# A change to a kernel

A Trainium2 kernel in Tile. Each change is traced through the code before it is run; then its result is given, and at the end why.

## The inputs

From the reference program:

~~~python
D_MODEL = 1024
BATCH = 1
SEQ = 512
DEPTH = 2
DEC_BATCH = 1
DEC_SEQ = 256
PAST_LEN = 128
HEAD_DIM = 64
N_ATT_HEADS = 8
D_ATT = N_ATT_HEADS * HEAD_DIM
D_CONV = D_MODEL - D_ATT
D_IN = 3 * D_ATT + 2 * D_CONV
CONV_KERNEL = 31
FFN_CONV_KERNEL = 3
D_FF = 2816
DILATED_PATTERNS = ((128, 1), (512, 4), (2048, 16))
N_BUCKETS = 32
REL_MAX_DIST = 1024
EPS = 1e-6
NEG = -1e30
ATT_SCALE = 1.0 / math.sqrt(HEAD_DIM)
kernel_name = "hybrid_dilated_conformer_encoder"
_drawn_inputs = setup_inputs
def setup_inputs(seed: int = 0) -> dict:
    key = jax.random.key(seed)
    ks = jax.random.split(key, 20)
    f32 = jnp.float32
    nrm = lambda k, shape, s: jax.random.normal(k, shape, f32) * s
    return {
        "x_prompt": nrm(ks[0], (BATCH, SEQ, D_MODEL), 1.0),
        "x_sample": nrm(ks[1], (DEC_BATCH, DEC_SEQ, D_MODEL), 1.0),
        "c_prompt": nrm(ks[2], (BATCH, D_MODEL), 1.0),
        "c_sample": nrm(ks[3], (DEC_BATCH, D_MODEL), 1.0),
        "rel_bias": nrm(ks[4], (N_BUCKETS, N_ATT_HEADS), 0.5),
        "norm1_g": 1.0 + nrm(ks[5], (DEPTH, D_MODEL), 0.05),
        "norm2_g": 1.0 + nrm(ks[6], (DEPTH, D_MODEL), 0.05),
        "w_ada": nrm(ks[7], (DEPTH, D_MODEL, 6 * D_MODEL), 0.5 * D_MODEL ** -0.5),
        "b_ada": nrm(ks[8], (DEPTH, 6 * D_MODEL), 0.02),
        "w_in": nrm(ks[9], (DEPTH, D_MODEL, D_IN), D_MODEL ** -0.5),
        "q_norm_g": 1.0 + nrm(ks[10], (DEPTH, HEAD_DIM), 0.05),
        "k_norm_g": 1.0 + nrm(ks[11], (DEPTH, HEAD_DIM), 0.05),
        "conv_dw_w": nrm(ks[12], (DEPTH, CONV_KERNEL, D_CONV), CONV_KERNEL ** -0.5),
        "conv_dw_b": nrm(ks[13], (DEPTH, D_CONV), 0.02),
        "conv_ln_g": 1.0 + nrm(ks[14], (DEPTH, D_CONV), 0.05),
        "conv_ln_b": nrm(ks[15], (DEPTH, D_CONV), 0.02),
        "w_out": nrm(ks[16], (DEPTH, D_MODEL, D_MODEL), D_MODEL ** -0.5),
        "w_up": nrm(ks[17], (DEPTH, D_MODEL, 2 * D_FF), D_MODEL ** -0.5),
        "ffn_dw_w": nrm(ks[18], (DEPTH, FFN_CONV_KERNEL, D_FF), FFN_CONV_KERNEL ** -0.5),
        "w_down": nrm(ks[19], (DEPTH, D_FF, D_MODEL), D_FF ** -0.5),
    }
def setup_inputs(seed=0):
    import zlib
    import numpy as np
    out = dict(_drawn_inputs(seed))
    spreads = {}
    factors = {'rel_bias': 3.025,
     'norm1_g': 4.844,
     'q_norm_g': 8.0,
     'k_norm_g': 8.0,
     'conv_dw_b': 8.0,
     'conv_ln_g': 4.951,
     'conv_ln_b': 8.0}
    for name, (base, spread) in spreads.items():
        noise = np.random.default_rng([zlib.crc32(name.encode()), seed]).standard_normal(out[name].shape)
        drawn = base * np.exp(spread * noise) if base else spread * noise
        out[name] = __import__('jax').numpy.asarray(drawn.astype(out[name].dtype))
    for name, factor in factors.items():
        out[name] = (out[name] * factor).astype(out[name].dtype)
    return out
~~~

## The kernel

This version passes the check below.

~~~python
import heapq
import math
from contextlib import ExitStack
import numpy as np
import concourse.bass as bass
import concourse.tile as tile
from concourse import mybir
from concourse._compat import with_exitstack
from concourse.masks import make_identity
F32 = mybir.dt.float32
F32R = mybir.dt.float32r
AF = mybir.ActivationFunctionType
ALU = mybir.AluOpType
PSUM = bass.MemoryType.PSUM
P = 128
D = 1024
NT = 768
S0, S1 = 512, 256
GROUPS = ((0, S0), (S0, S1))
L = 2
KD = D // P
HD = 64
NH = 8
DFF = 2816
NF = DFF // P
TAPS = 31
PAD = TAPS // 2
OFF1 = S0 + PAD
UPW = NT + 3 * PAD
ACW = NT + PAD
EPS = 1e-6
BIG = 1e30
CHUNKS = (4, 4, 4, 4, 2, 4)
RAW = 6
ACT = 32
AR = 2
PAIRS = 4
ADA_MIX = (2, 20)
ADA_FFN = (2, 56)
LIVE = 5
TABLES = 3
PTS = 3
AHEAD = 0.3
LATE = 0.5
CONV_SLACK = 0.6
SIDE_SLACK = 2.0
class Times:
    def __init__(self):
        self.free = {}
        self.ready = {}
    def of(self, *aps):
        return max([self.ready.get(a.tensor.name, 0.0) for a in aps] or [0.0])
def _width(a):
    return math.prod(list(a.shape)[1:])
class Engine:
    def __init__(self, times, engine, name):
        self.t, self.e, self.name = times, engine, name
        times.free[name] = 0.0
    def cost(self, op, out, ins, kw):
        n = max(_width(out), max([_width(a) for a in ins] or [0]) if op == "tensor_reduce" else 0)
        space = any(a.space == PSUM for a in ins)
        if self.name == "DVE":
            pointer = sum(_width(a) == 1 for a in ins) > 0 and op in ("scalar_tensor_tensor",)
            rate = 0.55 if op in ("tensor_scalar", "tensor_copy", "tensor_scalar_mul") and not space and n >= 64 else 1.042
            return (n * rate + 150 + 65 * pointer + 85 * ("accum_out" in kw)) / 1e3
        if self.name == "ACT":
            fixed = 160 if space else 200
            return (n * 0.833 + fixed + 80 * (not isinstance(kw.get("scale", 1.0), float)) + 190 * ("accum_out" in kw)) / 1e3
        if self.name == "POOL":
            return 2.4 if kw.get("op") == ALU.pow else (n * 2.15 + 200) / 1e3
        return 0.0
    def __getattr__(self, op):
        f = getattr(self.e, op)
        def call(*args, par=1, **kw):
            named = [kw[k] for k in ("out", "accum_out") if isinstance(kw.get(k), bass.AP)]
            ins = [a for k, a in kw.items() if isinstance(a, bass.AP) and k not in ("out", "accum_out")]
            plain = [a for a in args if isinstance(a, bass.AP)]
            outs = named if "out" in kw else plain[:1] + named
            ins += plain if "out" in kw else plain[1:]
            r = f(*args, **kw)
            t = self.t
            start = max(t.free[self.name], t.free["PE"] if self.name != "PE" else 0.0, t.of(*ins))
            if self.name == "PE":
                if op == "transpose":
                    d, late = 0.109, 0.2
                else:
                    m = args[2] if len(args) > 2 else kw["rhs"]
                    n = _width(m)
                    d = (n * 0.4336 + 7 if m.dtype == F32R else max(n * 1.7, 200)) / 1e3 / par
                    late = 0.2
                t.free["PE"] = start + d
                end = start + d + late
            else:
                end = t.free[self.name] = start + self.cost(op, outs[0], ins, kw)
                end += 0.06
            for o in outs:
                t.ready[o.tensor.name] = end
            return r
        return call
class Queue:
    def __init__(self, times, engine, issue):
        self.t, self.e, self.issue = times, engine, issue
    def dma_start(self, out, in_, **kw):
        r = self.e.dma_start(out=out, in_=in_, **kw)
        t = self.t
        size = _width(out) * 4 * (out.shape[0] / 128) / 4096
        start = max(t.free.get("DMA", 0.0), t.free["PE"], t.of(in_))
        t.free["DMA"] = start + 2.6 * size
        t.ready[out.tensor.name] = start + 1.7 + 3.4 * size
        return r
@with_exitstack
def encoder(ctx: ExitStack, tc: tile.TileContext, xT, cT, rel_bias, onehot, nlog, wada, wadaT, wada_g2, bada,
            norm_g, wada0, w_in, qk_g, conv_w, conv_v, w_out, w_up, ffn_w, w_down, yT):
    nc = tc.nc
    ctx.enter_context(tc.manual_schedule())
    times = Times()
    T, V, S, G = (Engine(times, e, n) for e, n in ((nc.tensor, "PE"), (nc.vector, "DVE"), (nc.scalar, "ACT"), (nc.gpsimd, "POOL")))
    Q, QG = Queue(times, nc.sync, 0), Queue(times, nc.gpsimd, 1)
    pool = lambda name, bufs, **k: ctx.enter_context(tc.tile_pool(name=name, bufs=bufs, **k))
    const = pool("const", 1)
    act = pool("act", ACT)
    wraw = pool("wraw", RAW)
    whl = pool("whl", PAIRS)
    att = pool("att", 4)
    small = pool("small", 6)
    psum = pool("psum", 8, space=PSUM)
    dram = pool("dram", 1, space=bass.MemoryType.DRAM)
    def at(name):
        return act.tile([P, NT], F32R, tag="act", name=name)
    def af(name):
        return act.tile([P, NT], F32, tag="act", name=name)
    def wide(name, w):
        return act.tile([P, w], F32, tag="wide", name=name, bufs=5)
    def bank(name):
        return psum.tile([P, 512], F32, tag="ps", name=name)
    busy = [0]
    def tmp(name, held=True):
        busy[0] += held
        return att.tile([P, 512], F32, tag="sp", name=name, bufs=6)
    def st(name, n):
        return small.tile([P, n], F32, tag=f"s{n}", name=name)
    seq = [0]
    due = []
    done = set()
    demand = {}
    side = {"gen": None}
    conv_bg = {"gen": None}
    beat = [0.0]
    def now():
        return times.free["PE"]
    def when(fn, *aps, late=0.0):
        seq[0] += 1
        heapq.heappush(due, (max(times.of(*aps), now()) + late, seq[0], fn))
    def after(dt, fn):
        when(fn, late=dt)
    def run_due():
        while due and due[0][0] <= now() + AHEAD:
            heapq.heappop(due)[2]()
    def slack(name):
        return times.free[name] - now()
    def conv_step(force=False):
        while conv_bg["gen"] is not None and (force or slack("DVE") < CONV_SLACK):
            r = next(conv_bg["gen"], 0)
            if r == 0:
                conv_bg["gen"] = None
            if r < 2 or force:
                return
    def side_step():
        if side["gen"] is not None and next(side["gen"], 0) == 0:
            side["gen"] = None
    def tick(main=True):
        run_due()
        if main:
            feed()
        conv_step()
        if main and side["gen"] is not None and slack("ACT") < SIDE_SLACK and slack("DVE") < SIDE_SLACK:
            side_step()
    def behind(name, fn, lead=0.6):
        after(max(slack(name) - lead, 0.0), fn)
    def wait(*keys):
        for key in keys:
            while key not in done:
                if key in demand:
                    demand.pop(key)()
                    continue
                if side["gen"] is not None and slack("ACT") < SIDE_SLACK and slack("DVE") < SIDE_SLACK:
                    side_step()
                conv_step()
                if due:
                    t, _, fn = heapq.heappop(due)
                    times.free["PE"] = max(now(), t)
                    fn()
                elif side["gen"] is not None:
                    side_step()
                elif conv_bg["gen"] is not None:
                    conv_step(True)
                elif key not in done:
                    raise RuntimeError(f"nothing left to emit for {key}")
    ident = const.tile([P, P], F32, name="ident")
    make_identity(nc, ident)
    ones = const.tile([P, 1], F32, name="ones")
    V.memset(ones, 1.0)
    mhalf = const.tile([P, 16], F32, name="mhalf")
    V.memset(mhalf, -0.5)
    sel = const.tile([P, 2], F32, name="sel")
    V.memset(sel, 0.0)
    for j in range(4):
        for g in range(2):
            V.tensor_copy(sel[32 * j:32 * j + 32, g:g + 1], ident[32 * j:32 * j + 32, 32 * j + g:32 * j + g + 1])
    def load_const(name, src):
        t = const.tile(list(src.shape), F32, name=name)
        Q.dma_start(t, src)
        return t
    c_sb = load_const("c_sb", cT)
    sc = const.tile([P, KD, 32], F32, name="sc")
    V.memset(sc, 0.0)
    S.activation(sc[:, :, 0:2], c_sb, AF.Silu)
    bada_sb = load_const("bada_sb", bada)
    ng_sb = load_const("ng_sb", norm_g)
    qkg_sb = load_const("qkg_sb", qk_g)
    x = [const.tile([P, NT], F32, name=f"x{j}") for j in range(KD)]
    for j in range(KD):
        Q.dma_start(x[j], xT[:, j, :])
    stream = []
    def ada_items(l, kind, js):
        return [("a", l, kind, j, q) for j in js for q in range(2)]
    def layer_items(l):
        mix = [w_in[l, u] for u in range(20)]
        mix += [w_out[l, u] for u in range(8)]
        ff, u0, f = [], 0, 0
        pend = 0
        for n, nk in enumerate(CHUNKS):
            hold = nk if n == len(CHUNKS) - 1 else 1
            for i in range(nk):
                ff += [w_up[l, 2 * f], w_up[l, 2 * f + 1]]
                f += 1
                if i == hold - 1:
                    ff += [w_down[l, u0 + q] for q in range(pend)]
                    u0 += pend
            pend = nk
        ff += [w_down[l, u0 + q] for q in range(pend)]
        return [("w", a) for a in mix], [("w", a) for a in ff]
    def spread(items, extra, first, last):
        out, n = [], 0
        for i, it in enumerate(items):
            out.append(it)
            while n < len(extra) and i >= first + n * (last - first) / len(extra):
                out.append(extra[n])
                n += 1
        return out
    for l in range(L):
        mix, ff = layer_items(l)
        if l == 0:
            mix = spread(mix, ada_items(0, 2, range(KD // 2)) + ada_items(0, 1, range(KD)), *ADA_MIX)
        if l + 1 < L:
            late = [("d", l + 1, 8 * c + j) for c in (1, 0, 2, 4, 3, 5) for j in range(KD)]
            if l == 0:
                late = [("d", 0, 40 + j) for j in range(KD)] + late
            ff = spread(ff, late, *ADA_FFN)
        stream += mix + ff
    raws = [it[1] if it[0] == "w" else wada[it[3] + KD * (it[2] == 2), it[4]] if it[0] == "a" else wada_g2[it[2] - 40] if it[1] == 0 else wadaT[it[1] - 1, it[2]] for it in stream]
    loaded = []
    state = {"item": 0, "live": 0, "n": 0, "fed": 0.0, "hold": True, "freed": 0}
    ready = []
    def load_ahead(limit=RAW):
        while len(loaded) < len(raws) and len(loaded) - state["freed"] < limit:
            r = wraw.tile([P, 8 * P], F32, tag="raw", name=f"raw{len(loaded)}", bufs=RAW + 1)
            Q.dma_start(r, raws[len(loaded)])
            loaded.append(r)
    mod = [const.tile([P, 48, 2], F32, name=f"mod{l}") for l in range(L)]
    A = [const.tile([P, 2, KD, 2], F32, name=f"A{l}") for l in range(L)]
    opened = {}
    def ada_rows(ps, w, k0):
        for k in range(w.shape[1]):
            c = 32 * ((k0 + k) % 4)
            T.matmul(ps[c:c + 32, :256], sc[:, k0 + k, :], w[:, k, :],
                     start=(k0 + k < 4), stop=(k0 + k >= 4), tile_position=(0, c), par=4)
    def ada_columns(l, kind, j, ps):
        r = small.tile([P, 256], F32, tag="ar", name=f"ar{l}{kind}{j}", bufs=AR)
        S.activation(r, ps[:, :256], AF.Copy)
        def second():
            p2 = bank(f"adb{l}{kind}{j}")
            cols = (8 + j, j) if kind == 0 else (32 + j, 24 + j) if kind == 1 else (16 + 2 * j, 17 + 2 * j)
            for i, c in enumerate(cols):
                T.matmul(p2[:, 2 * i:2 * i + 2], r[:, i * P:(i + 1) * P], sel, start=True, stop=True)
            for i, c in enumerate(cols):
                V.tensor_scalar_add(mod[l][:, c, :], p2[:, 2 * i:2 * i + 2], bada_sb[:, l, c:c + 1])
            if kind < 2:
                V.tensor_scalar(A[l][:, kind, j, :], mod[l][:, cols[0], :], 1.0, ng_sb[:, l, kind, j:j + 1],
                                        op0=ALU.add, op1=ALU.mult)
            done.add(("mod", l, kind, j))
        when(second, r)
    def ada(l, kind, j, q, r):
        if q == 0:
            opened[l, kind, j] = bank(f"ada{l}{kind}{j}")
        ps = opened[l, kind, j]
        ada_rows(ps, r.rearrange("p (k n) -> p k n", k=4), 4 * q)
        if q == 1:
            ada_columns(l, kind, j, ps)
    rows = {}
    def condition_rows():
        for g in range(2):
            t = rows[g] = att.tile([P, 1024], F32, tag="PT", name=f"cr{g}", bufs=3)
            for b in range(2):
                p = bank(f"cr{g}{b}")
                for k in range(4):
                    T.transpose(p[:, k * P:(k + 1) * P], sc[:, 4 * b + k, g:g + 1].to_broadcast([P, P]), ident)
                S.activation(t[:, 512 * b:512 * b + 512], p, AF.Copy)
        rows["out"] = att.tile([P, 1024], F32, tag="PT", name="cro", bufs=3)
    def ada_dots(l, t, r):
        if not rows:
            condition_rows()
        for g in range(2):
            V.tensor_tensor_reduce(out=rows["out"], in0=r, in1=rows[g], op0=ALU.mult, op1=ALU.add, scale=1.0,
                                           scalar=0.0, accum_out=mod[l][:, t, g:g + 1])
        if t % 8 == 7:
            c = t // 8
            m = mod[l][:, 8 * c:8 * c + 8, :]
            V.tensor_tensor(m, m, bada_sb[:, l, 8 * c:8 * c + 8].unsqueeze(2).to_broadcast([P, 8, 2]), op=ALU.add)
            if c in (1, 4):
                h = c // 4
                V.scalar_tensor_tensor(A[l][:, h], m, 1.0, ng_sb[:, l, h].unsqueeze(2).to_broadcast([P, KD, 2]),
                                               op0=ALU.add, op1=ALU.mult)
            if c in (0, 3):
                for j in range(KD):
                    done.add(("mod", l, c // 3, j))
    def consume():
        i = state["item"]
        it = stream[i]
        state["item"] += 1
        load_ahead()
        r = loaded[i]
        state["fed"] = now()
        if it[0] != "w":
            (ada if it[0] == "a" else ada_dots)(*it[1:], r)
            state["freed"] += 1
            load_ahead()
            return
        n = state["n"]
        state["n"] += 1
        state["live"] += 1
        hi = whl.tile([P, 8 * P], F32R, tag="hi", name=f"wh{n}")
        lo = wraw.tile([P, 8 * P], F32R, tag="raw", name=f"wl{n}", bufs=RAW + 1)
        S.activation(hi, r, AF.Copy)
        if n < 3:
            (G if n < 2 else V).tensor_tensor(lo, r, hi.bitcast(F32), op=ALU.subtract)
        else:
            S.activation(lo, r, AF.Copy, scale=-1.0)
            QG.dma_start(out=lo, in_=r, accum_op=ALU.add)
        ready.append((hi, lo))
    def feed():
        if not state["hold"] and state["item"] < len(stream) and now() - state["fed"] >= 1.3:
            if stream[state["item"]][0] == "w":
                go = len(ready) < 2 and state["live"] < PAIRS
            else:
                go = slack("DVE") < 1.0 or not ready
            if go:
                consume()
    def unit():
        while not ready:
            consume()
        return ready.pop(0)
    def release(n=1):
        state["live"] -= n
        state["freed"] += n
        load_ahead()
    def kslices(u):
        return [(u[0][:, k * P:(k + 1) * P], u[1][:, k * P:(k + 1) * P]) for k in range(8)]
    def three(ps, wh, wl, xh, xl, first, last):
        T.matmul(ps, wl, xh, start=first, stop=False)
        T.matmul(ps, wh, xl, start=False, stop=False)
        T.matmul(ps, wh, xh, start=False, stop=last)
    def span(g):
        o, w = GROUPS[g]
        return slice(o, o + w)
    def product(units, xs, name, keys=None):
        out = [[], []]
        for g, (o, w) in enumerate(GROUPS):
            pss = [bank(f"{name}_{i}{g}")[:, :w] for i in range(len(units))]
            n = len(units[0])
            for k in range(n):
                if keys:
                    wait((*keys, k, g))
                for ps, u in zip(pss, units):
                    three(ps, *u[k], xs[k][0][:, span(g)], xs[k][1][:, span(g)], k == 0, k == n - 1)
                    tick()
            out[g] = pss
        return [[out[0][i], out[1][i]] for i in range(len(units))]
    def rowcast(r, n, name):
        p = bank(name)
        for i in range(n):
            T.transpose(p[:, i * P:(i + 1) * P], r[:, i:i + 1].to_broadcast([P, P]), ident)
        return p
    def rstd(p, n, scale, name):
        v = st(name + "v", 16)
        V.tensor_scalar(v[:, :n], p, scale, EPS, op0=ALU.mult, op1=ALU.add)
        r = st(name + "r", 16)
        G.tensor_tensor(r[:, :n], v[:, :n], mhalf[:, :n], op=ALU.pow)
        return r
    def square_sums(l, h, g, hs):
        o, w = GROUPS[g]
        n = w // P
        tag = f"{l}{h}{g}"
        held = {}
        def add(j):
            sq = tmp(f"sq{tag}{j}", False)
            S.activation(sq[:, :w], x[j][:, span(g)], AF.Square)
            when(lambda: gather(j, sq), sq)
        def gather(j, sq):
            if j > 0:
                V.tensor_tensor(sq[:, :w], held["sq"][:, :w], sq[:, :w], op=ALU.add)
            held["sq"] = sq
            if j == KD - 1:
                when(sums, sq, late=LATE)
        def sums():
            p = bank(f"ns{tag}")
            for i in range(n):
                T.matmul(p[:, i:i + 1], held["sq"][:, i * P:(i + 1) * P], ones, start=True, stop=True)
            r = rstd(p[:, :n], n, 1.0 / D, f"n{tag}")
            when(lambda: cast(r), r, late=LATE)
        def cast(r):
            rb = rowcast(r, n, f"nb{tag}")
            when(lambda: tile_of(0, rb), rb)
        def tile_of(j, rb):
            if hs[j] is None:
                hs[j] = (at(f"h{l}{h}_{j}h"), at(f"h{l}{h}_{j}l"))
            wait(("mod", l, h, j))
            modulate(l, h, j, (g,), hs[j], (rb[:, :w],), G)
            if j + 1 < KD:
                behind("DVE", lambda: tile_of(j + 1, rb))
        return add
    def modulate(l, h, j, groups, h2, rb, lo_engine):
        parts = []
        for g, r in zip(groups, rb):
            w = GROUPS[g][1]
            t = tmp(f"t{l}{h}{j}{g}", False)[:, :w]
            V.tensor_tensor(t, x[j][:, span(g)], r, op=ALU.mult)
            V.tensor_scalar(t, t, A[l][:, h, j, g:g + 1], mod[l][:, 24 * h + j, g:g + 1], op0=ALU.mult, op1=ALU.add)
            parts.append((t, h2[0][:, span(g)], h2[1][:, span(g)]))
        for t, hi, lo in parts:
            S.activation(hi, t, AF.Copy)
        for t, hi, lo in parts:
            lo_engine.tensor_tensor(lo, t, hi.bitcast(F32), op=ALU.subtract)
        for g in groups:
            done.add(("h", l, h, j, g))
    def accumulate(l, gate, ot, g, ps):
        V.scalar_tensor_tensor(x[ot][:, span(g)], ps, mod[l][:, gate + ot, g:g + 1], x[ot][:, span(g)],
                                       op0=ALU.mult, op1=ALU.add)
    def part(l, gate, xs, name):
        nk = len(xs)
        for q in range(nk):
            u = kslices(unit())
            for i in range(8 // nk):
                ot = q * (8 // nk) + i
                (ps,) = product([u[i * nk:(i + 1) * nk]], xs, f"{name}_{ot}")
                for g in range(2):
                    accumulate(l, gate, ot, g, ps[g])
            release()
    def last_part(l, gate, xs, name, nxt, need=None):
        us = []
        for g, (o, w) in enumerate(GROUPS):
            if need:
                wait((need, g))
            add = nxt and square_sums(*nxt[:2], g, nxt[2])
            for ot in range(KD):
                if g == 0 and ot % 2 == 0:
                    us.append(kslices(unit()))
                ps = bank(f"{name}_{ot}{g}")[:, :w]
                for k in range(4):
                    three(ps, *us[ot // 2][4 * (ot % 2) + k], xs[k - 4][0][:, span(g)], xs[k - 4][1][:, span(g)], k == 0, k == 3)
                    tick()
                accumulate(l, gate, ot, g, ps)
                if nxt:
                    when(lambda add=add, ot=ot: add(ot), x[ot])
                else:
                    Q.dma_start(yT[:, ot, span(g)], x[ot][:, span(g)])
                if g == 1 and ot % 2:
                    release()
    def setup():
        c = {}
        c["qkg"] = qkg_sb
        c["cw"] = load_const("cw_sb", conv_w)
        c["cv"] = load_const("cv_sb", conv_v)
        c["fw"] = load_const("fw_sb", ffn_w)
        qs = const.tile([P, L], F32, name="qs_sb")
        V.tensor_scalar_mul(qs, c["qkg"][:, :, 0], -1.0 / math.sqrt(HD))
        c["qs"] = qs
        return c
    bt = dram.tile([NH, 1024], F32, name="bt")
    def bias_by_distance():
        rb_sb = const.tile([32, NH], F32, name="rb_sb")
        Q.dma_start(rb_sb, rel_bias)
        for b in range(2):
            oh = af(f"oh{b}")
            nl = af(f"nl{b}")
            Q.dma_start(oh[:32, :512], onehot[:, b * 512:(b + 1) * 512])
            Q.dma_start(nl[:NH, :512], nlog[:, b * 512:(b + 1) * 512])
            def half(b=b, oh=oh, nl=nl):
                p = bank(f"bt{b}")
                T.matmul(p[:NH, :], rb_sb, oh[:32, :512], start=True, stop=True)
                V.scalar_tensor_tensor(nl[:NH, :512], p[:NH, :], -1.0, nl[:NH, :512], op0=ALU.mult, op1=ALU.add)
                Q.dma_start(bt[:, b * 512:(b + 1) * 512], nl[:NH, :512])
            after(12.0 + b, half)
    tables = []
    def bias_table(l, h):
        t = att.tile([P, 896], F32, tag="G", name=f"G{l}_{h}", bufs=3)
        a = bt[h:h + 1, :]
        Q.dma_start(t, bass.AP(tensor=a.tensor, offset=a.offset, ap=[[1, P], [1, 896]]))
        tables.append(t)
    def backward(a):
        (ps, pn), (fs, fn) = a.ap
        return bass.AP(tensor=a.tensor, offset=a.offset + fs * (fn - 1), ap=[[ps, pn], [-fs, fn]])
    def mixer(l, K, hs, nxt):
        cat = [None] * KD
        up = [None] * 4
        acc = [None] * 4
        qT = [None] * 4
        kT = [None] * 4
        vt = [None] * 4
        key = ("h", l, 0)
        def gate_tile(i, pv, pg):
            up[i] = wide(f"up{l}_{i}", UPW)
            G.memset(up[i][:, 0:PAD], 0.0)
            G.memset(up[i][:, PAD + S0:OFF1 + PAD], 0.0)
            G.memset(up[i][:, UPW - PAD:UPW], 0.0)
            for g, (o, w) in enumerate(GROUPS):
                sg = tmp(f"sg{l}{i}{g}", False)
                S.activation(sg[:, :w], pg[g], AF.Sigmoid)
                o2 = PAD + (OFF1 if g else 0)
                V.tensor_tensor(up[i][:, o2:o2 + w], pv[g], sg[:, :w], op=ALU.mult)
            done.add(("up", i))
        def conv_taps():
            for i in range(4):
                while ("up", i) not in done:
                    yield 1
                a = acc[i] = wide(f"acc{l}_{i}", ACW)
                V.tensor_scalar(a, up[i][:, 0:ACW], K["cw"][:, l, i, 0:1], K["cv"][:, l, 0, i:i + 1],
                                        op0=ALU.mult, op1=ALU.add)
                yield 2
                for t in range(1, TAPS):
                    V.scalar_tensor_tensor(a, up[i][:, t:t + ACW], K["cw"][:, l, i, t:t + 1], a,
                                           op0=ALU.mult, op1=ALU.add)
                    yield 2
                when(lambda i=i: mean(i), a, late=LATE)
        mu = st(f"mu{l}", 16)
        def mean(i):
            p = bank(f"lm{l}{i}")
            for c in range(6):
                o = c * P if c < 4 else OFF1 + (c - 4) * P
                T.matmul(p[:, c:c + 1], acc[i][:, o:o + P], ones, start=True, stop=True)
            if i == 0:
                V.tensor_scalar_mul(mu[:, :6], p[:, :6], 1.0 / 512)
            else:
                V.scalar_tensor_tensor(mu[:, :6], p[:, :6], 1.0 / 512, mu[:, :6], op0=ALU.mult, op1=ALU.add)
            if i == 3:
                when(lambda: centre(0), mu, late=LATE)
        def centre(g):
            o, w = GROUPS[g]
            o2 = OFF1 if g else 0
            n = w // P
            mb = rowcast(mu[:, 4 * g:4 * g + n], n, f"lb{l}{g}")
            sq = []
            def one(i):
                if i < 4:
                    z = acc[i][:, o2:o2 + w]
                    V.tensor_tensor(z, z, mb[:, :w], op=ALU.subtract)
                    sq.append(tmp(f"ls{l}{g}{i}", False))
                    S.activation(sq[i][:, :w], z, AF.Square)
                if i > 1:
                    V.tensor_tensor(sq[i - 1][:, :w], sq[i - 2][:, :w], sq[i - 1][:, :w], op=ALU.add)
                if i < 4:
                    behind("DVE", lambda: one(i + 1))
                else:
                    when(lambda: variance(g, sq[3]), sq[3], late=LATE)
            one(0)
        def variance(g, sq):
            o, w = GROUPS[g]
            n = w // P
            p2 = bank(f"lv{l}{g}")
            for a in range(n):
                T.matmul(p2[:, a:a + 1], sq[:, a * P:(a + 1) * P], ones, start=True, stop=True)
            r = rstd(p2[:, :n], n, 1.0 / 512, f"lr{l}{g}")
            if g == 0:
                after(0.1, lambda: centre(1))
            when(lambda: scale_shift(g, r), r, late=LATE)
        def scale_shift(g, r):
            if ("att", 3) not in done or g == 1 and ("conv", 0) not in done:
                after(0.8, lambda: scale_shift(g, r))
                return
            o, w = GROUPS[g]
            o2 = OFF1 if g else 0
            rb = rowcast(r, w // P, f"lrb{l}{g}")
            zs = [a[:, o2:o2 + w] for a in acc]
            def one(i):
                if i < 4:
                    if cat[4 + i] is None:
                        cat[4 + i] = (at(f"cch{l}{i}"), at(f"ccl{l}{i}"))
                    z = zs[i]
                    V.tensor_tensor(z, z, rb[:, :w], op=ALU.mult)
                    S.activation(z, z, AF.Silu, scale=K["cv"][:, l, 1, i:i + 1], bias=K["cv"][:, l, 2, i:i + 1])
                    S.activation(cat[4 + i][0][:, span(g)], z, AF.Copy)
                if i > 0:
                    hi, lo = cat[3 + i]
                    V.tensor_tensor(lo[:, span(g)], zs[i - 1], hi[:, span(g)].bitcast(F32), op=ALU.subtract)
                if i < 4:
                    behind("DVE", lambda: one(i + 1))
                else:
                    done.add(("conv", g))
            one(0)
        def tokens(hh, name, evacuate):
            us = [unit() for _ in range(2)]
            us = [(a.rearrange("p (k n) -> p k n", k=4), b.rearrange("p (k n) -> p k n", k=4)) for a, b in us]
            for pr in range(3):
                ps = bank(f"{name}{l}{hh}{pr}")
                for a in range(2):
                    sl = slice((2 * pr + a) * P, (2 * pr + a + 1) * P)
                    for k in range(KD):
                        three(ps[:, a * 256:(a + 1) * 256], hs[k][0][:, sl], hs[k][1][:, sl],
                              us[k // 4][0][:, k % 4, :], us[k // 4][1][:, k % 4, :], k == 0, k == KD - 1)
                        tick()
                evacuate(pr, ps)
            release(2)
        def values(hh):
            for hp in (2 * hh, 2 * hh + 1):
                vt[hp] = af(f"v{l}_{hp}")
            def evacuate(pr, ps):
                for i in range(2):
                    S.activation(vt[2 * hh + i][:, pr * 256:(pr + 1) * 256].rearrange("p (a n) -> p a n", a=2),
                                         ps.rearrange("p (a n) -> p a n", a=2)[:, :, i * P:(i + 1) * P], AF.Copy)
            tokens(hh, "v", evacuate)
            done.add(("v", hh))
        def qk(hh, t):
            dst = (qT, kT)[t]
            for hp in (2 * hh, 2 * hh + 1):
                dst[hp] = af(f"{'qk'[t]}T{l}_{hp}")
            gain = K["qs"][:, l:l + 1] if t == 0 else K["qkg"][:, l, 1:2]
            def evacuate(pr, ps):
                tag = f"{l}{t}{hh}{pr}"
                heads = lambda a: a.rearrange("p (a d) -> p a d", d=HD)
                sq = tmp(f"hq{tag}")
                S.activation(sq, ps, AF.Square)
                def moments():
                    ss = st(f"hs{tag}", 16)
                    V.tensor_reduce(out=ss[:, :8], in_=heads(sq), op=ALU.add, axis=mybir.AxisListType.X)
                    busy[0] -= 1
                    r = rstd(ss[:, :8], 8, 1.0 / HD, f"hr{tag}")
                    when(lambda: scale(r), r)
                def scale(r):
                    qn = tmp(f"hn{tag}")
                    V.tensor_tensor(heads(qn), heads(ps), r[:, :8].unsqueeze(2).to_broadcast([P, 8, HD]), op=ALU.mult)
                    when(lambda: turn(qn), qn, late=LATE)
                def turn(qn):
                    pt = bank(f"hb{tag}")
                    for a in range(2):
                        for i in range(2):
                            T.transpose(pt[:, i * 256 + a * P:i * 256 + (a + 1) * P],
                                                qn[:, a * 256 + i * P:a * 256 + (i + 1) * P], ident)
                    busy[0] -= 1
                    for i in range(2):
                        S.activation(dst[2 * hh + i][:, pr * 256:(pr + 1) * 256],
                                             pt[:, i * 256:(i + 1) * 256], AF.Copy, scale=gain)
                    if pr == 2:
                        done.add(("qk"[t], hh))
                when(moments, sq)
            tokens(hh, "qk"[t], evacuate)
        def attention():
            steps = [(hp, g, qh, qi) for hp in range(4) for g, (o, w) in enumerate(GROUPS) for qh in range(w // 256)
                     for qi in range(2)]
            live = [0]
            pts = {}
            split = {}
            for n in range(TABLES):
                bias_table(l, n)
            base = len(tables) - TABLES
            last = {}
            for n, (hp, g, qh, qi) in enumerate(steps):
                last[hp] = n
            def part_of(hp, t):
                x = (qT, kT)[t][hp]
                hi, lo = (at(f"{'qk'[t]}{c}{l}_{hp}") for c in "hl")
                S.activation(hi, x, AF.Copy)
                V.tensor_tensor(lo, x, hi.bitcast(F32), op=ALU.subtract)
                split[hp, t] = (hi, lo)
            def start(n):
                hp, g, qh, qi = steps[n]
                o, w = GROUPS[g]
                i = 2 * qh + qi
                nk = w // P
                tag = f"{l}{hp}{g}{i}"
                (q_hi, q_lo), (k_hi, k_lo) = split[hp, 0], split[hp, 1]
                banks = [bank(f"s{tag}{s}") for s in range(2)]
                for m, (q, k) in enumerate(((q_lo, k_hi), (q_hi, k_lo), (q_hi, k_hi))):
                    for s in range(2):
                        T.matmul(banks[s][:, :w], q[64 * s:64 * s + 64, o + i * P:o + (i + 1) * P],
                                 k[64 * s:64 * s + 64, o:o + w], start=(m == 0), stop=(m == 2), par=1.35)
                for s in range(2):
                    live[0] += 1
                    one(n, s, banks[s])
                tick(False)
            def one(n, s, ps):
                hp, g, qh, qi = steps[n]
                o, w = GROUPS[g]
                i = 2 * qh + qi
                nk = w // P
                tag = f"{l}{hp}{g}{i}{s}"
                hold = {}
                nm = st(f"nm{tag}", 1)
                den = small.tile([P, 1], F32, tag="den", name=f"den{tag}")
                def soft():
                    sp = hold["sp"] = tmp(f"sp{tag}")
                    G = tables[base + 2 * hp + s]
                    c0 = 384 - P * i
                    V.tensor_tensor_reduce(out=sp[:, :w], in0=ps[:, :w], in1=backward(G[:, 896 - c0 - w:896 - c0]),
                                                   op0=ALU.add, op1=ALU.min, scale=1.0, scalar=3e38, accum_out=nm)
                    S.activation(sp[:, :w], sp[:, :w], AF.Exp, scale=-1.0, bias=nm, accum_out=den)
                    if last[hp] == n and 2 * hp + s + TABLES < NH:
                        bias_table(l, 2 * hp + s + TABLES)
                    when(normal, den)
                def normal():
                    sp = hold["sp"]
                    V.reciprocal(den, den)
                    S.activation(sp[:, :w], sp[:, :w], AF.Copy, scale=den)
                    when(turn, sp, late=LATE)
                def turn():
                    sp = hold["sp"]
                    busy[0] -= 1
                    if qi == 0:
                        pts[hp, g, qh, s] = att.tile([P, 4, 256], F32, tag="PT", name=f"PT{tag}", bufs=PTS)
                    PT = pts[hp, g, qh, s]
                    pt = bank(f"tp{tag}")
                    for kt in range(nk):
                        T.transpose(pt[:, kt * P:(kt + 1) * P], sp[:, kt * P:(kt + 1) * P], ident)
                    S.activation(PT[:, :nk, qi * P:(qi + 1) * P], pt[:, :w].rearrange("p (k q) -> p k q", k=nk), AF.Copy)
                    live[0] -= 1
                    if s == 1 and qi == 1:
                        when(values_, PT, pts[hp, g, qh, 0], late=LATE)
                def values_():
                    po = bank(f"o{tag}")
                    for kt in range(nk):
                        for s_ in range(2):
                            T.matmul(po[64 * s_:64 * s_ + 64, :256],
                                             vt[hp][:, o + kt * P:o + (kt + 1) * P][:, HD * s_:HD * s_ + HD],
                                             pts[hp, g, qh, s_][:, kt, :], start=(kt == 0), stop=(kt == nk - 1), skip_group_check=True, par=2)
                    if cat[hp] is None:
                        cat[hp] = (at(f"cah{l}{hp}"), at(f"cal{l}{hp}"))
                    hi, lo = cat[hp]
                    sl = slice(o + qh * 256, o + (qh + 1) * 256)
                    S.activation(hi[:, sl], po[:, :256], AF.Copy)
                    V.tensor_tensor(lo[:, sl], po[:, :256], hi[:, sl].bitcast(F32), op=ALU.subtract)
                    if g == 1:
                        done.add(("att", hp))
                when(soft, ps)
            made = set()
            for n, (hp, g, qh, qi) in enumerate(steps):
                for t in range(2):
                    while ("qk"[t], hp // 2) not in done:
                        yield 1
                    if (hp, t) not in made:
                        made.add((hp, t))
                        part_of(hp, t)
                        yield 1
                while ("v", (hp - 1) // 2 if hp else 0) not in done or live[0] + 2 > LIVE or busy[0] > 3:
                    yield 1
                start(n)
                yield 1
        for k in list(done):
            if k[0] in ("up", "q", "k", "v", "att", "conv"):
                done.discard(k)
        conv_bg["gen"] = conv_taps()
        if l == 0:
            us = [kslices(ready.pop(0)) for _ in range(3)]
            ada_first(1)
            r = [[bank(f"c0_{i}{g}")[:, :w] for g, (o, w) in enumerate(GROUPS)] for i in range(3)]
            for k in range(KD):
                if k + 2 < KD:
                    ada_first(k + 2)
                else:
                    state["hold"] = False
                if k + 1 < KD:
                    after(0.0, lambda k=k: first_tile(k + 1, rb0))
                wait((*key, k, 1))
                for i in range(3):
                    for g, (o, w) in enumerate(GROUPS):
                        three(r[i][g], *us[i][k], hs[k][0][:, span(g)], hs[k][1][:, span(g)], k == 0, k == KD - 1)
                        tick()
            release(3)
            gate_tile(0, r[0], r[1])
            pv = r[2]
            (pg,) = product([kslices(unit())], hs, f"c{l}_1")
            release()
            gate_tile(1, pv, pg)
            after(4.0, bias_by_distance)
        else:
            us = [kslices(unit()) for _ in range(2)]
            r = product(us, hs, f"c{l}_0", key)
            release(2)
            gate_tile(0, *r)
        for i in range(2 - l, 4):
            (pv,) = product([kslices(unit())], hs, f"cv{l}_{i}")
            release()
            (pg,) = product([kslices(unit())], hs, f"cg{l}_{i}")
            release()
            gate_tile(i, pv, pg)
        values(0)
        qk(0, 0)
        qk(0, 1)
        side["gen"] = attention()
        qk(1, 0)
        qk(1, 1)
        values(1)
        wait(("att", 0), ("att", 1))
        part(l, 16, cat[0:2], f"pa{l}")
        wait(("att", 2), ("att", 3))
        part(l, 16, cat[2:4], f"pb{l}")
        wait(("conv", 0))
        last_part(l, 16, cat, f"pc{l}", nxt, "conv")
    def ffn(l, K, hs, nxt):
        key = ("h", l, 1)
        def hidden(f, ua, ug):
            gc = af(f"gc{l}_{f}")
            hi, lo = at(f"hh{l}_{f}"), at(f"hl{l}_{f}")
            for g, (o, w) in enumerate(GROUPS):
                z = gc[:, o:o + w]
                w0, w1, w2 = (K["fw"][:, l, f, t:t + 1] for t in range(3))
                S.activation(z, ug[g], AF.Copy, scale=w1)
                V.scalar_tensor_tensor(z[:, 1:], ug[g][:, :w - 1], w0, z[:, 1:], op0=ALU.mult, op1=ALU.add)
                V.scalar_tensor_tensor(z[:, :w - 1], ug[g][:, 1:], w2, z[:, :w - 1], op0=ALU.mult, op1=ALU.add)
                S.activation(z, z, AF.Gelu_apprx_tanh)
                V.tensor_tensor(z, ua[g], z, op=ALU.mult)
            S.activation(hi, gc, AF.Copy)
            G.tensor_tensor(lo, gc, hi.bitcast(F32), op=ALU.subtract)
            return hi, lo
        f = 0
        pend = []
        for n, nk in enumerate(CHUNKS):
            hold = nk if n == len(CHUNKS) - 1 else 1
            hid = []
            for i in range(nk):
                if f == 0:
                    us = [kslices(unit()) for _ in range(2)]
                    a, g = product(us, hs, f"u{l}_{f}", key)
                    release(2)
                else:
                    (a,) = product([kslices(unit())], hs, f"a{l}_{f}")
                    release()
                    (g,) = product([kslices(unit())], hs, f"g{l}_{f}")
                    release()
                hid.append(hidden(f, a, g))
                f += 1
                if i == hold - 1 and pend:
                    part(l, 40, pend, f"pd{l}_{n}")
            pend = hid
        last_part(l, 40, pend, f"pe{l}", nxt)
    first = []
    def load_first(n):
        while len(first) < min(KD, n):
            j = len(first)
            parts = []
            for q, (k0, k1) in enumerate(((0, 3), (3, 6), (6, 8))):
                t = af(f"ad0{j}{q}").rearrange("p (k n) -> p k n", k=3)
                Q.dma_start(t[:, :k1 - k0, :], wada0[j, k0:k1].rearrange("k p n -> p k n"))
                parts.append((t[:, :k1 - k0, :], k0))
            first.append(parts)
    def ada_first(j):
        load_first(j + 5)
        ps = bank(f"ada00{j}")
        for t, k0 in first[j]:
            ada_rows(ps, t, k0)
        ada_columns(0, 0, j, ps)
    load_first(1)
    load_ahead(3)
    load_first(5)
    load_ahead(5)
    hs = [None] * KD
    def first_norm():
        sq = None
        for j in range(KD):
            t = af(f"sq{j}")
            S.activation(t, x[j], AF.Square)
            if sq is not None:
                V.tensor_tensor(t, sq, t, op=ALU.add)
            sq = t
        p = bank("ns00")
        for i in range(6):
            T.matmul(p[:, i:i + 1], sq[:, i * P:(i + 1) * P], ones, start=True, stop=True)
        r = rstd(p[:, :6], 6, 1.0 / D, "n00")
        ada_first(0)
        rb = af("rb0")
        for g, (o, w) in enumerate(GROUPS):
            pb = rowcast(r[:, 4 * g:4 * g + w // P], w // P, f"nb00{g}")
            V.tensor_copy(rb[:, span(g)], pb[:, :w])
        return rb
    def first_tile(j, rb):
        wait(("mod", 0, 0, j))
        hs[j] = (at(f"h00_{j}h"), at(f"h00_{j}l"))
        modulate(0, 0, j, range(2), hs[j], [rb[:, span(g)] for g in range(2)], V)
    rb0 = first_norm()
    consume()
    first_tile(0, rb0)
    for _ in range(2):
        consume()
    K = setup()
    for l in range(L):
        h2 = [None] * KD
        mixer(l, K, hs, (l, 1, h2))
        h3 = [None] * KD
        ffn(l, K, h2, (l + 1, 0, h3) if l + 1 < L else None)
        hs = h3
def _bucket(rel):
    n = -rel
    half = 16
    ret = (n < 0).astype(np.int32) * half
    n = np.abs(n)
    max_exact = half // 2
    large = max_exact + (np.log(np.maximum(n, 1) / max_exact) / np.log(1024 / max_exact)
                         * (half - max_exact)).astype(np.int32)
    large = np.minimum(large, half - 1)
    return (ret + np.where(n < max_exact, n, large)).astype(np.int32)
def _distance_constants():
    d = 511 - np.arange(1024)
    onehot = np.zeros((32, 1024), np.float32)
    onehot[_bucket(d), np.arange(1024)] = 1.0
    count = np.zeros(1024, np.int64)
    for window, dil in ((128, 1), (512, 4), (2048, 16)):
        count += (d % dil == 0) & (np.abs(d) <= (window // (2 * dil)) * dil)
    nlog = np.where(count > 0, -np.log(np.maximum(count, 1)), BIG).astype(np.float32)
    return onehot, np.ascontiguousarray(np.broadcast_to(nlog, (NH, 1024)))
def _tiles(w, nk, nn):
    l, k, n = w.shape
    w = w.reshape(l, k // (P * nk), nk, P, n // nn, nn)
    return np.ascontiguousarray(w.transpose(0, 4, 1, 3, 2, 5)).reshape(l, n // nn, k // (P * nk), P, nk * nn)
def _parts(w, chunks):
    out, k0 = [], 0
    for nk in chunks:
        no = 8 // nk
        c = w[:, k0 * P:(k0 + nk) * P].reshape(L, nk, P, nk, no, P)
        out.append(c.transpose(0, 3, 2, 4, 1, 5).reshape(L, nk, P, 8 * P))
        k0 += nk
    return np.ascontiguousarray(np.concatenate(out, 1))
def _layout(i):
    f = {k: np.asarray(v) for k, v in i.items()}
    xs = np.concatenate([f["x_prompt"][0], f["x_sample"][0]], 0)
    cs = np.concatenate([f["c_prompt"], f["c_sample"]], 0)
    onehot, nlog = _distance_constants()
    col = lambda a: np.ascontiguousarray(np.moveaxis(a.reshape(*a.shape[:-1], -1, P), -1, 0))
    ca = np.ascontiguousarray
    w_in = f["w_in"]
    feat = _tiles(w_in, 8, P)[:, :, 0]
    tok = _tiles(w_in[:, :, :1536], 4, 256)
    half = lambda t, hh: [tok[:, 2 * t + hh, q] for q in range(2)]
    order = [feat[:, 12 + i + 4 * s] for i in range(4) for s in range(2)]
    order += half(2, 0) + half(0, 0) + half(1, 0) + half(0, 1) + half(1, 1) + half(2, 1)
    w_up = _tiles(f["w_up"], 8, P).reshape(L, 2, NF, P, 8 * P).transpose(0, 2, 1, 3, 4).reshape(L, 2 * NF, P, 8 * P)
    wa = f["w_ada"].reshape(L, 2, 4, P, 6, KD, P)
    wa = wa[0]
    wg = wa[:, :, :, 2].reshape(2, 4, P, KD // 2, 2, P).transpose(3, 0, 2, 1, 4, 5)
    ws = [np.stack([wa[:, :, :, a], wa[:, :, :, b]], 4).transpose(3, 0, 2, 1, 4, 5) for a, b in ((1, 0), (4, 3))]
    wa0 = ws[0].transpose(0, 1, 3, 2, 4, 5).reshape(KD, KD, P, 256)
    wa = np.concatenate([ws[1], wg]).reshape(KD + KD // 2, 2, P, 8 * P)
    return {
        "xT": ca(xs.T.reshape(KD, P, NT).transpose(1, 0, 2)),
        "cT": ca(cs.T.reshape(KD, P, 2).transpose(1, 0, 2)),
        "rel_bias": ca(f["rel_bias"]),
        "onehot": onehot,
        "nlog": nlog,
        "wada": ca(wa),
        "wadaT": ca(f["w_ada"][1:].reshape(L - 1, D, 48, P).transpose(0, 2, 3, 1)),
        "wada_g2": ca(f["w_ada"][0, :, 5 * D:].reshape(D, KD, P).transpose(1, 2, 0)),
        "bada": col(f["b_ada"]),
        "norm_g": col(np.stack([f["norm1_g"], f["norm2_g"]], 1)),
        "wada0": ca(wa0),
        "w_in": np.stack(order, 1),
        "qk_g": ca(np.stack([np.concatenate([f[n], f[n]], 1) for n in ("q_norm_g", "k_norm_g")], 1).transpose(2, 0, 1)),
        "conv_w": ca(f["conv_dw_w"].reshape(L, TAPS, 4, P).transpose(3, 0, 2, 1)),
        "conv_v": col(np.stack([f["conv_dw_b"], f["conv_ln_g"], f["conv_ln_b"]], 1)),
        "w_out": _parts(f["w_out"], (2, 2, 4)),
        "w_up": w_up,
        "ffn_w": ca(f["ffn_dw_w"].reshape(L, 3, NF, P).transpose(3, 0, 2, 1)),
        "w_down": _parts(f["w_down"], CHUNKS),
    }
def kernel(**inputs):
    import concourse.bacc as bacc
    from concourse.bass_utils import run_bass_kernel_spmd
    nc = bacc.Bacc("TRN2", target_bir_lowering=False, num_devices=1, dynamic_dma_scratch_size=1024)
    arrays, args = {}, []
    for name, a in _layout(inputs).items():
        arrays[f"in_{name}"] = a
        args.append(nc.dram_tensor(f"in_{name}", a.shape, mybir.dt.from_np(a.dtype), kind="ExternalInput").ap())
    args.append(nc.dram_tensor("out_y", (P, KD, NT), F32, kind="ExternalOutput").ap())
    with tile.TileContext(nc) as tc:
        encoder(tc, *args)
    r = run_bass_kernel_spmd(nc, [arrays], core_ids=[0])
    y = r.results[0]["out_y"].transpose(2, 1, 0).reshape(NT, D)
    return y[None, :S0].copy(), y[None, S0:].copy()
~~~

## The check

Each version is built for the chip and then run in the instruction-level simulator with its race detector on. The run must end, and the outputs must be finite and agree with the reference within bounds. A version can fail by a data race, a semaphore race, a deadlock, NaN or inf, wrong values, a read of memory that it has not written, or a refusal by the build. The simulator fills memory that was never written with NaN and refuses most reads of bytes that still belong to an earlier tile. Tile gives a tile its slot at its first write; tiles of one tag take their slots in the order in which the code first writes them, while other ready work may be reordered; a deadlock over slots is found when the kernel is built. The race detector takes semaphore waits and drains, with what follows from them, as order. Queue order serves between TensorE's matmuls and transposes, except in the row-tile case below; on another engine it does not order a compute instruction's write after an earlier compute instruction's read, whatever the distance. It also counts as data races, when nothing orders them, two engines on one PSUM bank and 32-partition quadrant, reads included; two matmuls from different row tiles of one tiling mode into one bank and quadrant; and two Pool instructions in which different Q7 cores both read or both write the same 16 partitions, the cores being counted from each operand's start partition. A wait on an engine's compute instruction covers its earlier compute instructions. Most reads of SBUF or PSUM bytes last written under another tensor's name are refused, padding included.

## Change 1, to the kernel above

~~~diff
--- before.py
+++ after.py
@@ -37,6 +37,7 @@
 PAIRS = 4
 ADA_MIX = (2, 20)
 ADA_FFN = (2, 56)
+MIX = (0, 1, 2, 3, 8, 9, 10, 11, 12, 13, 4, 5, 14, 15, 16, 17, 6, 7, 18, 19)
 LIVE = 5
 TABLES = 3
 PTS = 3
@@ -44,6 +45,7 @@
 LATE = 0.5
 CONV_SLACK = 0.6
 SIDE_SLACK = 2.0
+DIRECT = 2.0
 class Times:
     def __init__(self):
         self.free = {}
@@ -225,7 +227,7 @@
     def ada_items(l, kind, js):
         return [("a", l, kind, j, q) for j in js for q in range(2)]
     def layer_items(l):
-        mix = [w_in[l, u] for u in range(20)]
+        mix = [w_in[l, u] for u in MIX]
         mix += [w_out[l, u] for u in range(8)]
         ff, u0, f = [], 0, 0
         pend = 0
@@ -342,7 +344,7 @@
         hi = whl.tile([P, 8 * P], F32R, tag="hi", name=f"wh{n}")
         lo = wraw.tile([P, 8 * P], F32R, tag="raw", name=f"wl{n}", bufs=RAW + 1)
         S.activation(hi, r, AF.Copy)
-        if n < 3:
+        if n < 3 or not ready and slack("DVE") < DIRECT:
             (G if n < 2 else V).tensor_tensor(lo, r, hi.bitcast(F32), op=ALU.subtract)
         else:
             S.activation(lo, r, AF.Copy, scale=-1.0)
@@ -352,8 +354,11 @@
         if not state["hold"] and state["item"] < len(stream) and now() - state["fed"] >= 1.3:
             if stream[state["item"]][0] == "w":
                 go = len(ready) < 2 and state["live"] < PAIRS
+            elif stream[state["item"]][0] == "d":
+                go = slack("DVE") < 1.0 or not ready
             else:
-                go = slack("DVE") < 1.0 or not ready
+                load_ahead()
+                go = not ready or state["item"] < len(loaded) and times.of(loaded[state["item"]]) <= now()
             if go:
                 consume()
     def unit():
@@ -667,6 +672,8 @@
             steps = [(hp, g, qh, qi) for hp in range(4) for g, (o, w) in enumerate(GROUPS) for qh in range(w // 256)
                      for qi in range(2)]
             live = [0]
+            held = [0]
+            turned = {}
             pts = {}
             split = {}
             for n in range(TABLES):
@@ -723,8 +730,12 @@
                     when(turn, sp, late=LATE)
                 def turn():
                     sp = hold["sp"]
+                    if held[0] == PTS if qi == 0 else (hp, g, qh, s) not in pts:
+                        after(0.4, turn)
+                        return
                     busy[0] -= 1
                     if qi == 0:
+                        held[0] += 1
                         pts[hp, g, qh, s] = att.tile([P, 4, 256], F32, tag="PT", name=f"PT{tag}", bufs=PTS)
                     PT = pts[hp, g, qh, s]
                     pt = bank(f"tp{tag}")
@@ -732,9 +743,15 @@
                         T.transpose(pt[:, kt * P:(kt + 1) * P], sp[:, kt * P:(kt + 1) * P], ident)
                     S.activation(PT[:, :nk, qi * P:(qi + 1) * P], pt[:, :w].rearrange("p (k q) -> p k q", k=nk), AF.Copy)
                     live[0] -= 1
-                    if s == 1 and qi == 1:
-                        when(values_, PT, pts[hp, g, qh, 0], late=LATE)
+                    if qi == 1:
+                        turned[hp, g, qh] = turned.get((hp, g, qh), 0) + 1
+                        if turned[hp, g, qh] == 2:
+                            when(values_, *(pts[hp, g, qh, s_] for s_ in range(2)), late=LATE)
                 def values_():
+                    if ("v", hp // 2) not in done:
+                        after(0.4, values_)
+                        return
+                    held[0] -= 2
                     po = bank(f"o{tag}")
                     for kt in range(nk):
                         for s_ in range(2):
@@ -795,18 +812,22 @@
             r = product(us, hs, f"c{l}_0", key)
             release(2)
             gate_tile(0, *r)
-        for i in range(2 - l, 4):
+        def conv_in(i):
             (pv,) = product([kslices(unit())], hs, f"cv{l}_{i}")
             release()
             (pg,) = product([kslices(unit())], hs, f"cg{l}_{i}")
             release()
             gate_tile(i, pv, pg)
+        if l:
+            conv_in(1)
         values(0)
         qk(0, 0)
         qk(0, 1)
         side["gen"] = attention()
+        conv_in(2)
         qk(1, 0)
         qk(1, 1)
+        conv_in(3)
         values(1)
         wait(("att", 0), ("att", 1))
         part(l, 16, cat[0:2], f"pa{l}")
~~~

### Trace

1. The diff, in order.
   - `MIX` permutes the 20 `w_in` units in the stream.
   - `DIRECT` lets `consume` compute `lo` on DVE (tags "hi", "raw").
   - `feed` gates "a" items on the raw tile's modelled arrival, after a `load_ahead()`; "d" items keep the old test.
   - `held` and `turned` are added in `attention`; `turn` can postpone itself (tags "PT", "sp").
   - `values_` is launched by whichever head turns second. It postpones until `("v", hp // 2)`, and takes 2 from `held`.
   - `conv_in(i)` replaces the loop. Calls for 2 and 3 move behind the start of attention (PSUM tag "ps", tag "wide").

2. Does the permuted stream match the consumers? `order` holds conv pairs at 0..7, then v0 at 8,9, q0 at 10,11, k0 at 12,13, q1 at 14,15, k1 at 16,17, v1 at 18,19. `MIX` gives 0,1,2,3 | 8,9 | 10,11 | 12,13 | 4,5 | 14,15 | 16,17 | 6,7 | 18,19. Layer 0 pops units 0,1,2 by `ready.pop(0)` and then 3. Layer 1 pops 0,1 and then `conv_in(1)` pops 2,3. Both go on values(0), qk(0,0), qk(0,1), conv_in(2), qk(1,0), qk(1,1), conv_in(3), values(1). All 20 agree, so no weight meets the wrong product.

3. The DVE `lo`: `V.tensor_tensor(lo, r, hi.bitcast(F32), op=ALU.subtract)` is the instruction already issued for n = 2. Both inputs are SBUF tiles starting at partition 0, so the quadrant hazard of two-input DVE operations does not arise. The value r − hi is what the copy plus accumulating DMA yields. `lo` is written before any matmul reads it in either branch.

4. Raw slots: can the extra `load_ahead()` overfill the 7 buffers? It keeps `len(loaded) - state["freed"] < limit` with limit 6. A consumed weight keeps only `lo`; `r` and `lo` overlap inside one `consume`, which makes 7 = RAW + 1. For an "a" item `freed` rises only after `ada` has emitted its matmuls. `state["item"] < len(loaded)` guards the index, and `times.of` already receives tiles elsewhere.

5. "ar" has 2 buffers, and "a" items now ignore DVE backlog. A third `ar` would need two `second` calls still pending. With 24 extras spread over 18 items, one extra per 0.75 weight, at most two stand together and every pair of q = 1 items has weights between. Weights are limited by `len(ready) < 2 and state["live"] < PAIRS`, and one unit occupies PE about 8 us (8 × 3 × (0.229 + 0.118)). `second` falls due as soon as ACT produces `r`. ACT backlog near 2 us for side work plus a few operations leaves one pending, seldom two. Only one `opened` bank exists at a time, as q = 0 and q = 1 stay in stream order.

6. First phase: 6 banks `c0_` are held when `hold` turns False at k = 6. The first "a" item opens a 7th bank. Unit 3 then makes live 4, so unit 4 must await `release(3)`. q = 1 adds `adb`, the eighth. That fits 8.

7. PSUM with `conv_in` running beside attention: a slot wait is harmless when the releasing readers are already emitted, so tiles with readers still to come are what counts. `conv_in` holds pv (2) and pg (2), an open ada bank adds 1, and `start` asks for 2 score banks: 7. `tick(False)` runs `run_due` at once, and the scores' 0.2 us lateness is inside AHEAD = 0.3, so `soft` is emitted there. `tp`, `po` and `adb` get their readers in the same function. Leftover qk banks (two at most, for the last `pr` groups) meet only the pv phase: pv 2 + ada 1 + qk 2 + scores 2 = 7. All stay within 8.

8. "wide" has 5 slots. With m accumulators started, at least m − 1 `up` tiles are finished, so at most 4 − (m − 1) are live, and the total is at most 5. Gating tile 2 or 3 later only lowers it. `conv_taps` yields 1 until `("up", i)`, and `conv_step` returns on that value, so no spin.

9. Does `turn` respect the 3 PT slots? `held[0] == PTS if qi == 0 else (hp, g, qh, s) not in pts` parses as a choice of tests. First trip: step 0 makes held 1 and 2. Step 1 writes the same tiles, `turned` reaches 2, and `values_` is queued. Step 2, s = 0 makes held 3; s = 1 postpones. `values_` subtracts 2, then emits the matmuls that read the two tiles, and the postponed turn proceeds to held 2. `held` drops before those matmuls but in the same function, so no PT is allocated between.

10. Can three half-pairs fill the slots for ever? If step n's s = 1 lags and step n+2 claims two, held is 3. Step n+1's s = 0 turns, live falls, step n+3 starts, pair n+2 completes and frees two. Three different pairs would need live beyond `LIVE` = 5 or strongly reordered completion.

11. Head pair 2 may begin before values(1): `start` for hp = 2 asks only v0. Its first `values_` now loops on `("v", 1)`, so `vt[2]` is never read as None. Meanwhile PT holds A0, A1, B0. B1 postpones, step n+3's s = 1 postpones, step n+4's two postpone. "sp" held is 4, momentarily 5.

12. Would those held "sp" tiles starve 6 slots before values(1) ends? `tokens` for v uses none, and qk is finished since hp = 2 requires `("q", 1)` and `("k", 1)`. `gate_tile` makes one `sg` at a time with its reader emitted immediately: 5 + 1 = 6. The layer norm's `centre`, with up to three live, needs conv tile 3's 31 taps after its gate, near 30 us of DVE, while values(1) takes about 17 us of PE. v1 is done first.

13. "act" has 32 slots. At hp = 1: hs 16, vt 2, cat[0] 2, split 4, qT/kT of pairs 2 and 3 4, vt 2 and 3 2: 30, and with cat[1] 32 if vt[0] is still held. At hp = 2 or 3 before v1: hs 16, vt[1], cat 4, second-half tiles 4 with 2 for a split: 27 to 29. The four `oh`/`nl` tiles finish about 17 us after conv 1, before attention, whose `bt` reads come some 51 us later.

14. PE, DVE and Pool accesses introduce no untracked pair: `conv_in`'s operations keep their engines, Pool operands start at partition 0, and semaphores come from Tile.

15. Weighing: weight order, banks, PT and wide slots close. The riskiest access is the postponed `values_` reading `vt[2]` while PT and "sp" tiles are held. `if ("v", hp // 2) not in done` and the `held` gate close it. What remains is schedule-dependent slot pressure among "sp", "ar" and LN temporaries, which would show as a deadlock. The forecast is a pass.

Verdict before the run: it passes the check (chance of passing: 75 in 100).

### Result

The version passed the check. It also gave the right result on a Trainium2 chip.

## Why change 1 passed

A near version deadlocked:

~~~text
DeadlockException: Deadlock detected!
Tile PT12101_11489 (needed by I-11493, InstActivation from kernel.py::82) is waiting for a slot of tag 'PT' of pool 'att' (bufs=3); all of that tag's slots are held by PT12020_11312, PT12021_11340, PT12100_11484.
Tile raw199_11588 (needed by I-11589, InstDMACopy from kernel.py::106) is waiting for a slot of tag 'raw' of pool 'wraw' (bufs=7); all of that tag's slots are held by raw196_11088, raw197_11251, raw198_11586, wl112_10946, wl113_11099, wl114_11270, wl115_11289.
If the tiles on a line above must be live at the same time, raise bufs= for their tag or give some of them another tag.
  line 999, in kernel: with tile.TileContext(nc) as tc:
~~~

From that version to this one:

~~~diff
--- before.py
+++ after.py
@@ -673,4 +673,6 @@
                      for qi in range(2)]
             live = [0]
+            held = [0]
+            turned = {}
             pts = {}
             split = {}
@@ -729,6 +731,10 @@
                 def turn():
                     sp = hold["sp"]
+                    if held[0] == PTS if qi == 0 else (hp, g, qh, s) not in pts:
+                        after(0.4, turn)
+                        return
                     busy[0] -= 1
                     if qi == 0:
+                        held[0] += 1
                         pts[hp, g, qh, s] = att.tile([P, 4, 256], F32, tag="PT", name=f"PT{tag}", bufs=PTS)
                     PT = pts[hp, g, qh, s]
@@ -738,7 +744,13 @@
                     S.activation(PT[:, :nk, qi * P:(qi + 1) * P], pt[:, :w].rearrange("p (k q) -> p k q", k=nk), AF.Copy)
                     live[0] -= 1
-                    if s == 1 and qi == 1:
-                        when(values_, PT, pts[hp, g, qh, 0], late=LATE)
+                    if qi == 1:
+                        turned[hp, g, qh] = turned.get((hp, g, qh), 0) + 1
+                        if turned[hp, g, qh] == 2:
+                            when(values_, *(pts[hp, g, qh, s_] for s_ in range(2)), late=LATE)
                 def values_():
+                    if ("v", hp // 2) not in done:
+                        after(0.4, values_)
+                        return
+                    held[0] -= 2
                     po = bank(f"o{tag}")
                     for kt in range(nk):
~~~

The easiest place to break is the "PT" pool, with `bufs=PTS`, or 3 slots. Each score pair needs two tiles from its qi = 0 turns until `values_` reads them, so a second pair can claim one slot but must not claim its second before the first pair's `values_` is emitted.

The near version lacked that limit. In its message, PT12101 (layer 1, hp 2, g 1, i 0, s 1) waits while PT12020 and PT12021 (the pair hp 2, g 0, qh 1) and PT12100 hold all three slots. Likely the ACT copy filling PT12101 was placed ahead of work needed to emit or finish the reads that free the first two. The wait on raw199 is likely a consequence: four of the seven "raw" slots are held by `wl` tiles whose matmuls cannot proceed.

In the passing version, `if held[0] == PTS if qi == 0 else (hp, g, qh, s) not in pts:` sends that turn back with `after(0.4, turn)`. `held[0] -= 2` runs only in `values_`, just before its reading matmuls are emitted, and only once `("v", hp // 2)` is done. `turned` launches `values_` when both heads have turned, since postponement may reverse their order.

The deciding rule, that a slot is reused only after its readers, comes from the message and the code.

The trace in hindsight. The forecast was right. Step 9 decided it: after A0, A1 and B0 the count is 3, and B1 postpones until `values_` takes 2 off. That is the exact position in the near version's message, two tiles of one pair plus one of the next. Step 10's bound recounts: two unfinished pairs leave 4 live halves, and a new start needs at most 3. Step 11's gate on `("v", hp // 2)` is printed, and step 12's 17 us (144 matmuls at 0.118) and 31 taps near 1 us each follow from the kernel's own cost model. 

The pass settles the doubts of step 15 about "sp", "ar" and the layer-norm temporaries for this build. Step 5's ACT backlog and step 7's "Leftover qk banks" were estimates rather than closed counts.

To carry over. When a change lets producers run in a different order ahead of the consumer that frees a pool's slots, count the claims at the point of emission and check that a claim over `bufs` is postponed until the freeing reads are emitted.
